# A change to a kernel

A Trainium2 kernel in raw Bass for eight cores. Each change is traced through the code before it is run; then its result is given, and at the end why.

## The inputs

From the reference program:

~~~python
D_MODEL = 1024
BATCH = 8
SEQ = 2048
DEPTH = 1
D_LRU = D_MODEL // 2
LRU_BLOCKS = 8
LRU_BW = D_LRU // LRU_BLOCKS
LRU_C = 8.0
CONV_WIDTH = 4
N_HEADS = 8
HEAD_DIM = 64
KV_GROUPS = 2
HEADS_PER_GROUP = N_HEADS // KV_GROUPS
D_ATT = N_HEADS * HEAD_DIM
D_KV = KV_GROUPS * HEAD_DIM
CMP_LEN = 32
CMP_STRIDE = 16
CMP_HID = 256
SEL_BLOCK = 64
SEL_TOPK = 8
WINDOW = 512
Q_BLOCK = 128
N_BRANCH = 3
FORCED_SCORE = 1.0e4
EPS = 1e-6
NEG = -1e30
SPLIT_SIZES = (D_LRU, D_LRU, D_ATT, D_KV, D_KV, D_KV, D_KV, D_KV, D_KV, D_ATT, N_HEADS * N_BRANCH)
D_IN = 2 * D_LRU + 2 * D_ATT + 6 * D_KV + N_HEADS * N_BRANCH
D_CAT = D_LRU + D_ATT
def setup_inputs(seed: int = 0) -> dict:
    key = jax.random.key(seed)
    ks = jax.random.split(key, 24)
    def nrm(k, shape, scale):
        return jax.random.normal(k, shape, jnp.float32) * scale
    a0 = jax.random.uniform(ks[9], (DEPTH, D_LRU), jnp.float32, 0.9, 0.999)
    return {
        "x": nrm(ks[0], (BATCH, SEQ, D_MODEL), 1.0),
        "norm_g": 1.0 + nrm(ks[1], (DEPTH, D_MODEL), 0.02),
        "w_in": nrm(ks[2], (DEPTH, D_MODEL, D_IN), D_MODEL ** -0.5),
        "conv_w": nrm(ks[3], (DEPTH, CONV_WIDTH, D_LRU), CONV_WIDTH ** -0.5),
        "conv_b": nrm(ks[4], (DEPTH, D_LRU), 0.01),
        "lru_wa": nrm(ks[5], (DEPTH, LRU_BLOCKS, LRU_BW, LRU_BW), LRU_BW ** -0.5),
        "lru_ba": nrm(ks[6], (DEPTH, D_LRU), 0.01),
        "lru_wi": nrm(ks[7], (DEPTH, LRU_BLOCKS, LRU_BW, LRU_BW), LRU_BW ** -0.5),
        "lru_bi": nrm(ks[8], (DEPTH, D_LRU), 0.01),
        "lru_lambda": jnp.log(a0) - jnp.log1p(-a0),
        "q_norm_g": 1.0 + nrm(ks[10], (DEPTH, HEAD_DIM), 0.02),
        "kc_norm_g": 1.0 + nrm(ks[11], (DEPTH, HEAD_DIM), 0.02),
        "ks_norm_g": 1.0 + nrm(ks[12], (DEPTH, HEAD_DIM), 0.02),
        "kw_norm_g": 1.0 + nrm(ks[13], (DEPTH, HEAD_DIM), 0.02),
        "cmp_pos": nrm(ks[14], (DEPTH, CMP_LEN, HEAD_DIM), 0.1),
        "cmp_k_w1": nrm(ks[15], (DEPTH, CMP_LEN * HEAD_DIM, CMP_HID), (CMP_LEN * HEAD_DIM) ** -0.5),
        "cmp_k_w2": nrm(ks[16], (DEPTH, CMP_HID, HEAD_DIM), CMP_HID ** -0.5),
        "cmp_v_w1": nrm(ks[17], (DEPTH, CMP_LEN * HEAD_DIM, CMP_HID), (CMP_LEN * HEAD_DIM) ** -0.5),
        "cmp_v_w2": nrm(ks[18], (DEPTH, CMP_HID, HEAD_DIM), CMP_HID ** -0.5),
        "w_out": nrm(ks[19], (DEPTH, D_CAT, D_MODEL), D_CAT ** -0.5),
    }
~~~

## The kernel

This version passes the check below. Parts that the changes do not touch are left out, as marked.

~~~python
import numpy as np
import ml_dtypes
from contextlib import ExitStack
import concourse.bass as bass
import concourse.mybir as mybir
from concourse.bass_utils import run_bass_kernel_spmd
F32 = mybir.dt.float32
BF16 = mybir.dt.bfloat16
AF = mybir.ActivationFunctionType
ALU = mybir.AluOpType
S = 2048
D = 1024
DIN = 2840
NEGM = -240000.0
EPS = 1e-6
BF = ml_dtypes.bfloat16
def slopes():
    return [2.0 ** (-(h + 1)) for h in range(8)]
def host_consts():
    c = {}
    ident = np.eye(128, dtype=np.float32)
    blockones = np.kron(np.eye(2), np.ones((64, 64))).astype(np.float32)
    ones = np.ones((128, 128), np.float32)
    c["cb"] = np.concatenate([ident, blockones, ones], axis=1).astype(BF)
    cs = np.arange(127) * 16
    ce = cs + 32
    ss = np.arange(32) * 64
    se = ss + 64
    ov = np.clip(np.minimum(ce[:, None], se[None, :]) - np.maximum(cs[:, None], ss[None, :]), 0, None) / 32.0
    vck = np.zeros((128, 2, 97), np.float32)
    vck[:127, :, 64] = 1.0
    vck[:127, :, 65:] = ov[:, None, :]
    c["vck"] = vck.reshape(128, 194).astype(BF)
    k = np.arange(S)
    krs = np.zeros((64, S), np.float32)
    krs[0] = 1.0
    krs[1] = k % 128
    krs[2] = k // 128
    krs[3] = 1.0
    krs[32:] = k[None, :] // 64 == np.arange(32)[:, None]
    c["krs"] = krs.astype(BF)
    n = np.arange(254) % 127
    krc = np.zeros((20, 254), np.float32)
    krc[0] = 1.0
    krc[1] = 16.0 * (n % 8) + 31.0
    krc[2] = n // 8
    krc[3] = 1.0
    krc[4:] = n[None, :] // 8 == np.arange(16)[:, None]
    c["krc"] = krc.astype(BF)
    qrows = np.zeros((2, 32, 16, 4, 128), np.float32)
    for h, sl in enumerate(slopes()):
        g, j = h // 4, h % 4
        qrows[g, 0, :, j, :] = -8.0 * sl * np.arange(128)
        qrows[g, 1, :, j, :] = 8.0 * sl
        qrows[g, 2, :, j, :] = 8.0 * sl * 128.0
        qrows[g, 3, :, j, :] = -8.0 * sl * 128.0 * np.arange(16)[:, None]
        for m_ in range(16):
            qrows[g, 4 + m_, :m_, j, :] = NEGM
    c["qrows"] = qrows.reshape(2, 32, 4 * S).astype(BF)
    A = np.zeros((128, 16, 32), np.float32)
    Bm = np.zeros((128, 16, 32), np.float32)
    for tt in range(16):
        tpos = tt * 128 + np.arange(128)
        cur = (tpos // 64)[:, None]
        m = np.arange(32)[None, :]
        forced = (m == 0) | (m == cur) | (m == cur - 1)
        A[:, tt, :] = np.where(forced, 0.0, np.where(m <= cur, 1.0, 0.0))
        Bm[:, tt, :] = np.where(forced, 1.0e4, np.where(m <= cur, 0.0, -1.0))
    c["cf"] = np.concatenate([A.reshape(128, 512), Bm.reshape(128, 512)], axis=1).astype(np.float32)
    return c
CF_A, CF_B = 0, 512
CF_W = 1024
V_G, V_CW, V_CB, V_BA, V_BI, V_LAM, V_GQ, V_GKS, V_GKW, V_GKC, V_CV = 0, 8, 24, 28, 32, 36, 40, 41, 42, 43, 44
V_W = 46
class Sig:
    def __init__(self, nc, es, name, step=1):
        self.sem = es.enter_context(nc.semaphore(name))
        self.step = step
    def to(self, n):
        return self.sem, n * self.step
def proj_jobs():
    jobs = []
    for tg in range(4):
        jobs += [("x", c, tg) for c in range(4)]
        if tg:
            jobs += [("ks", 0, tg - 1), ("kw", 0, tg - 1)]
        if tg == 2:
            jobs += [("kc", kv, t_) for t_ in (0, 1) for kv in (0, 1)] + [("tv", i, 0) for i in range(4)]
        if tg == 3:
            jobs += [("kc", kv, t_) for t_ in (2, 3) for kv in (0, 1)] + [("tv", i, 0) for i in range(4, 8)]
    jobs += [("ks", 0, 3), ("kw", 0, 3)] + [("tv", i, 0) for i in range(8, 16)]
    jobs += [("z", c, tg) for tg in range(4) for c in range(4)]
    jobs += [("q", p, tg) for tg in (3, 0, 1, 2) for p in range(4)]
    jobs += [("tz", i, 0) for i in range(16)]
    return jobs
def tensor_order():
    o = [("SQ", 0, kc) for kc in range(8)]
    for tg in range(4):
        last = tg == 3
        gates = [("GA", c, tg) for c in range(4)]
        sq = [] if last else [("SQ", tg + 1, kc) for kc in range(8)]
        if tg == 0:
            o += [("MM", "x", 0, 0), ("MM", "x", 1, 0)] + sq[0:2] + [("MM", "x", 2, 0)] + sq[2:4] + [("MM", "x", 3, 0)] + sq[4:8] + gates
            continue
        o += [("MM", "x", c, tg) for c in range(4)]
        o += [("MM", "ks", 0, tg - 1), ("MM", "kw", 0, tg - 1), ("NS", "ks", 0, tg - 1), ("NS", "kw", 0, tg - 1)] + sq
        if tg == 1:
            o += gates
        else:
            for n, (kv, t_) in enumerate([(kv, t_) for t_ in (2 * tg - 4, 2 * tg - 3) for kv in (0, 1)]):
                o += [("MM", "kc", kv, t_), gates[n]]
            o += [("MM", "tv", 4 * (tg - 2) + i, 0) for i in range(4)]
    o += [("MM", "ks", 0, 3), ("MM", "kw", 0, 3), ("NS", "ks", 0, 3), ("NS", "kw", 0, 3)]
    o += [("MM", "tv", i, 0) for i in range(8, 16)]
    o += [("MM", "z", c, tg) for tg in range(4) for c in range(4)]
    o += [("C0",), ("C1",), ("C2",)]
    qs = [(p, tg) for tg in (3, 0, 1, 2) for p in range(4)]
    for n, (p, tg) in enumerate(qs):
        o.append(("MM", "q", p, tg))
        if n == 1:
            o.append(("C3",))
        if n >= 2:
            o.append(("NS", "q") + qs[n - 2])
        if n == 5:
            o.append(("C4",))
    o += [("MM", "tz", 0, 0), ("NS", "q") + qs[14], ("MM", "tz", 1, 0), ("NS", "q") + qs[15]]
    o += [("MM", "tz", i, 0) for i in range(2, 16)]
    return o
def scalar_order():
    o = [("SQ", 0, kc) for kc in range(8)] + [("RS", 0), ("CC",)]
    sq = [("SQ", 1, kc) for kc in range(8)]
    o += [("BA", 0, 0), ("BA", 1, 0)] + sq[0:2] + [("BA", 2, 0)] + sq[2:4] + [("BA", 3, 0)] + sq[4:8] + [("RS", 1)]
    o += [("SI", c, 0) for c in range(4)]
    for tg in range(1, 5):
        p = tg - 1
        if tg < 4:
            o += [("EA", 0, p), ("EA", 1, p), ("BA", 0, tg), ("EA", 2, p), ("EA", 3, p), ("BA", 1, tg), ("LN", 0, p), ("BA", 2, tg), ("LN", 1, p),
                  ("BA", 3, tg), ("LN", 2, p), ("LN", 3, p)]
        else:
            o += [("EA", c, p) for c in range(4)] + [("LN", c, p) for c in range(4)]
        o += [("NS", "ks", 0, p), ("NS", "kw", 0, p), ("NR", "ks", 0, p), ("NR", "kw", 0, p)]
        if tg < 3:
            o += [("SQ", tg + 1, kc) for kc in range(8)] + [("RS", tg + 1)]
        if tg == 1:
            o += [("SI", c, tg) for c in range(4)]
        elif tg < 4:
            for c, (kv, t_) in enumerate([(kv, t_) for t_ in (2 * tg - 4, 2 * tg - 3) for kv in (0, 1)]):
                o += [("KC", kv, t_), ("SI", c, tg)]
    o += [("ZS", c, tg) for tg in range(4) for c in range(4)] + [("C1",), ("C2",), ("C3",)]
    qs = [(p, tg) for tg in (3, 0, 1, 2) for p in range(4)]
    for n in range(18):
        if n < 16:
            o.append(("NS", "q") + qs[n])
        if n >= 2:
            o.append(("NR", "q") + qs[n - 2])
        if n == 5:
            o.append(("C4",))
    o += [("TZ", i) for i in range(16)]
    return o
def vector_order():
    o = [("XB", 0)] + [("CV", c, 0) for c in range(4)] + [("XB", 1)]
    for tg in range(1, 5):
        p = tg - 1
        o += [("A2", c, p) for c in range(4)]
        if tg < 4:
            o += [("CV", 0, tg), ("CV", 1, tg), ("SC", 0, p), ("CV", 2, tg), ("SC", 1, p), ("CV", 3, tg), ("SC", 2, p), ("SC", 3, p)]
        else:
            o += [("SC", c, p) for c in range(4)]
        o += [("NR", "ks", 0, p), ("NR", "kw", 0, p)]
        if tg < 3:
            o.append(("XB", tg + 1))
        if tg in (2, 3):
            o += [("KC", kv, t_) for t_ in (2 * tg - 4, 2 * tg - 3) for kv in (0, 1)]
            o += [("TV", 4 * (tg - 2) + i) for i in range(4)]
    o += [("TV", i) for i in range(8, 16)] + [("C0",)]
    qs = [(p, tg) for tg in (3, 0, 1, 2) for p in range(4)]
    for n in range(2, 18):
        o.append(("NR", "q") + qs[n - 2])
        if n == 5:
            o.append(("C4",))
    return o
def gpsimd_order():
    o = [("W", 0), ("XC", 0, 0), ("W", 3)] + [("XC", c, 0) for c in range(1, 4)] + [("IX", c, 0) for c in range(4)]
    for tg in range(1, 5):
        for c in range(4):
            if tg < 4:
                o.append(("XC", c, tg))
            o.append(("U", c, tg - 1))
        if tg == 1:
            o += [("W", 5), ("W", 1)]
        if tg < 4:
            o += [("IX", c, tg) for c in range(4)]
        if tg == 3:
            o.append(("W", 2))
    o += [("W1",), ("W", 4)]
    o += [("ZM", c, tg) for tg in range(4) for c in range(4)]
    return o
LAG = 4
N_PT = 6
N_T = 7
QORDER = [15, 0, 14, 1, 13, 2, 12, 3, 11, 4, 10, 5, 9, 6, 8, 7]
def attn_units():
    units, grp = [], 0
    seq = [("c", 0), ("c", 1), ("w", 0), ("s", 0)]
    for r in range(1, 16):
        seq.append(("w", r))
        if r + 1 < 16:
            seq.append(("c", r + 1))
        seq.append(("s", r))
    for kind, pos in seq:
        i = QORDER[pos]
        if kind == "c":
            mine = [dict(kt=0, mask="cmp")]
        elif kind == "w":
            mine = [dict(kt=kt, mask="atri" if kt == i - 4 else "diag" if kt == i else None) for kt in range(max(0, i - 4), i + 1)]
        else:
            mine = [dict(kt=kt, mask="diag" if kt == i else None) for kt in range(i + 1)]
        grp += 1
        for k, u in enumerate(mine):
            u.update(kind=kind, i=i, pos=pos, grp=grp, first=(k == 0), last=(k == len(mine) - 1), idx=len(units))
            units.append(u)
    return units
def attn_slots(units):
    slots, due, fill = [], {}, []
    n_units = len(units)
    def at(t, *items):
        due.setdefault(t, []).extend(items)
    ready, freed = set(), set()
    owner = {u["grp"]: (u["pos"], u["kind"]) for u in units}
    t = s_n = pv_n = om_from = 0
    while pv_n < n_units or due or fill:
        for item in sorted(due.pop(t, []), key=lambda e: e[0] != "TK"):
            if item[0] == "OMS":
                fill += [("OM", item[1], h, kc) for h in range(2) for kc in range(8)]
            else:
                slots.append(item)
                if item[0] == "ST":
                    ready.add(item[1])
                elif item[0] == "ADD":
                    freed.add((item[1], "cws"[item[2]]))
        u = units[s_n] if s_n < n_units and s_n - pv_n <= LAG else None
        held = u is None or (u["kind"] == "s" and u["first"] and u["pos"] not in ready)
        if not held:
            slots.append(("S", u))
            slots.append(("E", u))
            if u["mask"]:
                slots.append(("M", u))
            s_n += 1
        pv = units[pv_n] if pv_n < n_units and (pv_n < s_n - LAG or (held and pv_n < s_n)) else None
        if pv and pv["last"] and pv["grp"] > N_T and owner[pv["grp"] - N_T] not in freed:
            pv = None
        for k in range(4 if pv is None or pv["first"] else 1):
            if fill and t >= om_from:
                om = fill.pop(0)
                slots.append(om)
                if om[3] == 7:
                    slots.append(("OE", om[1], om[2]))
                    om_from = t + 3
                    if om[2] == 1 and om[1] + 2 < 16:
                        at(t + 4, ("XL", om[1] + 2))
        if pv:
            pv_n += 1
            slots.append(("PV", pv))
            if pv["last"]:
                slots.append(("NV", pv))
                p = pv["pos"]
                if pv["kind"] == "c":
                    at(t + 1, ("TK", p))
                    at(t + 4, ("ST", p))
                elif pv["kind"] == "w":
                    at(t + 1, ("ADD", p, 0))
                else:
                    at(t + 1, ("ADD", p, 1))
                    at(t + 2, ("ADD", p, 2))
                    at(t + 5, ("TR", p))
                    at(t + 7, ("OMS", p))
        t += 1
    return slots
def build():
    nc = bass.Bass("TRN2", target_bir_lowering=False)
    es = ExitStack()
    with es:
        def din(name, shape, dt=F32):
            return nc.dram_tensor(name, list(shape), dt, kind="ExternalInput").ap()
        xT = din("xT", [D, S])
        xn = din("xn", [S, D])
        w_in = din("w_in", [D, DIN])
        w_out = din("w_out", [D, D])
# ... lines 289 to 302 left out
        y = nc.dram_tensor("y", [S, D], F32, kind="ExternalOutput").ap()
        def sb(name, shape, dt):
            return es.enter_context(nc.sbuf_tensor(name, list(shape), dt))
# ... lines 306 to 312 left out
        SG = sb("SG", [128, 16 * 24], F32)
# ... lines 314 to 327 left out
        TB = sb("TB", [128, 2240], BF16)
        PSA = es.enter_context(nc.psum_tensor("ps", [128, 4096], F32))
        PS = [PSA[:, i * 512:(i + 1) * 512] for i in range(8)]
# ... lines 331 to 336 left out
        Y = [A1[:, i * 2048:(i + 1) * 2048] for i in range(4)]
        Yhead = A1[:, 0:8192].rearrange("p (c g t) -> p c g t", c=4, g=4)[:, :, 1:4, 0:3]
        XC = [scr[:, 1024 + k * 512:1536 + k * 512] for k in range(4)]
        IT = [T0[:, k * 512:(k + 1) * 512] for k in range(2)]
        RT = [catT[:, 4 * S + k * 1024:4 * S + (k + 1) * 1024].bitcast(F32) for k in range(4)]
        MT = [catT[:, 6 * S + k * 1024:6 * S + (k + 1) * 1024].bitcast(F32) for k in range(4)]
# ... lines 343 to 355 left out
        WBUF = {0: (0, 1), 3: (1, 1), 1: (2, 1), 5: (3, 1), 2: (0, 2), 4: (1, 2)}
        WCOL = {"x": 0, "z": 1, "q": 2, "kc": 3, "ks": 3, "kw": 3, "tz": 4, "tv": 5}
# ... lines 358 to 360 left out
        SQC = scr[0:64, 2048:2302]
        KCR = T0[0:64, 0:254]
        w_outb = A2[:, 0:8192].rearrange("p (kc c) -> p kc c", kc=8)
        PT = [A2[:, 8192 + r * 1024:8192 + (r + 1) * 1024] for r in range(N_PT)]
        TR = [A3[:, k * 512:(k + 1) * 512] for k in range(N_T)]
# ... lines 366 to 368 left out
        SB = [PSA[:, 0:1024], PSA[:, 1024:2048]]
        OB = PSA[:, 2048:3072]
        OBc = OB.rearrange("p (g x) -> p g x", g=2)[:, :, 0:388].rearrange("p g (j c) -> p g j c", j=4)
        OBv = OB.rearrange("p (g x) -> p g x", g=2)[:, :, 0:260].rearrange("p g (j c) -> p g j c", j=4)
        PP = PS[6]
        MB = PS[7]
# ... lines 375 to 382 left out
        LO, HI = slice(0, 64), slice(64, 128)
        def tgs(tg):
            return slice(tg * 512, (tg + 1) * 512)
        jobs = proj_jobs()
        pj_at = {j: n + 1 for n, j in enumerate(jobs)}
        units = attn_units()
        aslots = attn_slots(units)
        n_units = len(units)
        NORMS = [("ks", 0, tg) if k == 0 else ("kw", 0, tg) for tg in range(4) for k in range(2)]
        NORMS += [("q", p, tg) for tg in (3, 0, 1, 2) for p in range(4)]
        norm_at = {j: n + 1 for n, j in enumerate(NORMS)}
        sq_at = {}
        for o in tensor_order():
            if o[0] in ("SQ", "NS"):
                sq_at[o[1:]] = len(sq_at) + 1
        def m_of(c, tg):
            return 4 * tg + c + 1
        def z_of(c, tg):
            return 4 * tg + c + 1
        def conv_of(m):
            return 3 * m if m <= 4 else 4 * m - 4
        def norm_bank(m):
            return 6 if m <= 8 else 4 + m % 2
        def norm_t2(m):
            return T2[:, 512:1024] if m <= 8 else T2[:, (m % 2) * 512:(m % 2 + 1) * 512]
        def sig(name, step=1):
            return Sig(nc, es, name, step)
# ... lines 410 to 463 left out
        a_vc = sig("a_vc")
        a_nln = sig("a_nln")
        a_nrs = sig("a_nrs")
        v_nm = sig("v_nm")
        v_tv = sig("v_tv")
        a_sz = sig("a_sz")
# ... lines 470 to 485 left out
        v_oe = sig("v_oe")
        ev_of = {(u["pos"], u["kind"]): u["grp"] for u in units}
        mk_at = {}
        for u in units:
            if u["mask"]:
                mk_at[u["idx"]] = len(mk_at) + 1
        sel_at = {s[1]: k + 1 for k, s in enumerate([s for s in aslots if s[0] == "ST"])}
        tr_at = {s[1]: k + 1 for k, s in enumerate([s for s in aslots if s[0] == "TR"])}
        ad_at = {s[1:]: k + 1 for k, s in enumerate([s for s in aslots if s[0] == "ADD"])}
        oe_at = {s[1:]: k + 1 for k, s in enumerate([s for s in aslots if s[0] == "OE"])}
        BRANCH = {"c": 0, "s": 1, "w": 2}
        def t_of(pos, kind):
            return TR[(ev_of[(pos, kind)] - 1) % N_T]
        def t_free(n):
            pos, kind = [k for k, v in ev_of.items() if v == n - N_T][0]
            return g_ad.to(ad_at[(pos, "cws".index(kind))])
        def tensor_program(pe):
            pe.wait_ge(*d_c.to(1))
            seen_w, seen_x = set(), 0
            for o in tensor_order():
                if o[0] == "SQ":
                    tg, kc = o[1:]
                    n = sq_at[(tg, kc)]
                    if kc == 0 and tg:
                        pe.wait_ge(*a_rs.to(2 * tg - 1))
                    pe.matmul(PS[7], ones, T1[:, (n % 2) * 512:(n % 2 + 1) * 512], start=(kc == 0), stop=(kc == 7))._wait_ge(*a_sq.to(n)).then_inc(p_sq.sem, 1)
                elif o[0] == "MM":
                    kind, i, tg = o[1:]
                    gi = WCOL[kind]
                    b, fill = WBUF[gi]
                    if gi not in seen_w:
                        seen_w.add(gi)
                        pe.wait_ge(*d_w[b].to(fill))
                    need = 8 * (i // 4 + 1) if kind in ("tv", "tz") else 8 * (tg + 1)
                    if need > seen_x:
                        seen_x = need
                        pe.wait_ge(*v_xb.to(need))
                    n = pj_at[o[1:]]
                    if n > 4:
                        pk, pi, ptg = jobs[n - 5]
                        if pk == "x":
                            pe.wait_ge(*v_cv.to(conv_of(m_of(pi, ptg))))
                        elif pk == "z":
                            pe.wait_ge(*a_zs.to(z_of(pi, ptg)))
                        elif pk == "kc":
                            pe.wait_ge(*v_kc2.to(2 * (2 * ptg + pi) + 2))
                            pe.wait_ge(*a_kc2.to(2 * (2 * ptg + pi) + 2))
                        elif pk == "tz":
                            pe.wait_ge(*a_sz.to(pi + 1))
                        elif pk == "tv":
                            pe.wait_ge(*v_tv.to(2 * pi + 2))
                        else:
                            pe.wait_ge(*v_nm.to(norm_at[(pk, pi, ptg)]))
                    bank = PS[(n - 1) % 4]
                    if kind in ("tv", "tz"):
                        cols = 280 if kind == "tv" else 512
                        wv = wst[b][:, 0:8 * cols].rearrange("p (kc c) -> p kc c", kc=8)
                        for kc in range(8):
                            mm = pe.matmul(bank[:, 0:cols], xb[kc][:, i * 128:(i + 1) * 128], wv[:, kc, :], start=(kc == 0), stop=(kc == 7))
                    else:
                        off = {"x": i * 128, "z": i * 128, "q": i * 128, "kc": i * 128, "ks": 256, "kw": 384}[kind]
                        wv = wst[b].rearrange("p (kc c) -> p kc c", kc=8)
                        for kc in range(8):
                            mm = pe.matmul(bank, wv[:, kc, off:off + 128], xb[kc][:, tgs(tg)], start=(kc == 0), stop=(kc == 7))
                    mm.then_inc(p_pj.sem, 1)
                elif o[0] == "GA":
                    c, tg = o[1:]
                    m = m_of(c, tg)
                    if m == 1:
                        pe.wait_ge(*d_cp.to(1))
                    else:
                        pe.wait_ge(*a_ga.to(m - 1))
                    pe.matmul(PS[4], wab[:, c * 128:(c + 1) * 128], XC[m % 4], start=True, stop=True)._wait_ge(*g_xc.to(m)).then_inc(p_ga.sem, 1)
                    if m > 1:
                        pe.wait_ge(*a_gi.to(m - 1))
                    pe.matmul(PS[5], wib[:, c * 128:(c + 1) * 128], XC[m % 4], start=True, stop=True).then_inc(p_gi.sem, 1)
                elif o[0] == "NS":
                    m, n = norm_at[o[1:]], sq_at[o[1:]]
                    if m in (9, 10):
                        pe.wait_ge(*a_gi.to(16))
                        pe.wait_ge(*a_hid.to(4))
                    elif m > 10:
                        pe.wait_ge(*a_nln.to(m - 2))
                    elif m > 1:
                        pe.wait_ge(*a_nln.to(m - 1))
                    pe.matmul(PS[norm_bank(m)], blockones, T1[:, (n % 2) * 512:(n % 2 + 1) * 512], start=True, stop=True)._wait_ge(*a_sq.to(n)).then_inc(p_sq.sem, 1)
                elif o[0] == "C0":
                    pe.wait_ge(*d_w1.to(1))
                    pe.wait_ge(*a_rs.to(7))
                    for kv in range(2):
                        for half in range(2):
                            for c in range(16):
                                mm = pe.matmul(PS[7][:, 400 + kv * 2 + half:401 + kv * 2 + half], w1_[kv][:, c, half * 128:(half + 1) * 128],
                                               posb[:, c:c + 1], start=(c == 0), stop=(c == 15))
                    mm.then_inc(p_bp.sem, 1)
                elif o[0] in ("C1", "C2"):
                    kv = 0 if o[0] == "C1" else 1
                    if kv == 0:
                        pe.wait_ge(*a_nln.to(8))
                        pe.wait_ge(*v_kc2.to(16))
                        pe.wait_ge(*a_kc2.to(16))
                    else:
                        pe.wait_ge(*a_gi.to(16))
                    hid = PS[6 - kv]
                    for g in range(2):
                        for half in range(2):
                            o0 = (half * 2 + g) * 127
                            for c in range(16):
                                mm = pe.matmul(hid[:, o0:o0 + 127], w1_[kv][:, c, half * 128:(half + 1) * 128],
                                               KB2[kv][g][:, c % 8, c // 8:c // 8 + 127], start=(c == 0), stop=(c == 15))
                    mm.then_inc(p_hid.sem, 1)
                elif o[0] == "C3":
                    pe.wait_ge(*v_bp.to(1))
                    pe.wait_ge(*a_hid.to(2))
                    for g in range(2):
                        for half in range(2):
                            mm = pe.matmul(PS[7][0:64, g * 127:(g + 1) * 127], w2_[0][:, half, :],
                                           hidT[:, half * 254 + g * 127:half * 254 + (g + 1) * 127], start=(half == 0), stop=(half == 1))
                    mm.then_inc(p_kc2.sem, 1)
                    pe.wait_ge(*a_hid.to(4))
                    for g in range(2):
                        for half in range(2):
                            mm = pe.matmul(PS[6][0:127, 256 + g * 64:256 + (g + 1) * 64],
                                           hidT[:, 508 + half * 254 + g * 127:508 + half * 254 + (g + 1) * 127], w2_[1][:, half, :],
                                           start=(half == 0), stop=(half == 1))
                    mm.then_inc(p_vc2.sem, 1)
                elif o[0] == "C4":
                    pe.wait_ge(*a_vc.to(1))
                    pe.matmul(PS[6][0:64, 0:254], blockones[0:64, 0:64], SQC, start=True, stop=True)._wait_ge(*a_kcs.to(1)).then_inc(p_kcn.sem, 1)
            pe.wait_ge(*a_sz.to(16))
            pe.wait_ge(*a_nln.to(24))
            pe.wait_ge(*a_kcr.to(1))
            pe.wait_ge(*d_qe.to(1))
            pe.wait_ge(*d_ke.to(1))
            pe.wait_ge(*d_kx.to(1))
            pe.wait_ge(*d_kcr.to(1))
            pe.wait_ge(*v_kc.to(1))
            pe.wait_ge(*a_vc.to(1))
            pe.wait_ge(*v_tv.to(32))
            seen_q = set()
            mb_free = v_kc.to(1)
            om_n = 0
            for s in aslots:
                if s[0] == "S":
                    u = s[1]
                    i, kt, kind = u["i"], u["kt"], u["kind"]
                    bank = SB[u["idx"] % 2]
                    qc = slice(i * 512, (i + 1) * 512)
                    if i // 4 not in seen_q:
                        seen_q.add(i // 4)
                        pe.wait_ge(*d_qx[i // 4].to(1))
                    if kind == "s" and u["first"]:
                        pe.wait_ge(*v_selc.to(2 * sel_at[u["pos"]]))
                    if u["idx"] >= 2:
                        pe.wait_ge(*a_e.to(u["idx"] - 1))
                    for g in range(2):
                        o = bank[:, g * 512:(g + 1) * 512]
                        if kind == "c":
                            mm = pe.matmul(o[0:127, :], Kc[0:84, g * 127:(g + 1) * 127], Qg[g][0:84, qc], start=True, stop=True)
                        elif kind == "w":
                            mm = pe.matmul(o, Kt[2 + g][0:68, kt * 128:(kt + 1) * 128], Qg[g][0:68, qc], start=True, stop=True)
                        else:
                            mm = pe.matmul(o, Kt[g][:, kt * 128:(kt + 1) * 128], Qg[g][:, qc], start=True, stop=True)
                    mm.then_inc(p_s.sem, 1)
                elif s[0] == "PV":
                    u = s[1]
                    P = PT[u["idx"] % N_PT]
                    if u["first"] and u["grp"] > 1:
                        pe.wait_ge(*v_ob.to(u["grp"] - 1))
                    if u["mask"]:
                        pe.wait_ge(*g_mk.to(mk_at[u["idx"]]))
                    else:
                        pe.wait_ge(*a_e.to(u["idx"] + 1))
                    for g in range(2):
                        for j in range(4):
                            c0 = (g * 4 + j) * 128
                            if u["kind"] == "c":
                                mm = pe.matmul(OB[:, g * 512 + j * 97:g * 512 + (j + 1) * 97], P[0:127, c0:c0 + 128],
                                               vctok[0:127, g * 97:(g + 1) * 97], start=(j == 0), stop=True, skip_group_check=True)
                            else:
                                mm = pe.matmul(OB[:, g * 512 + j * 65:g * 512 + (j + 1) * 65], P[:, c0:c0 + 128],
                                               vtok_v[:, 0 if u["kind"] == "s" else 1, u["kt"], g, :], start=(u["first"] and j == 0), stop=u["last"],
                                               skip_group_check=True)
                    if u["last"]:
                        mm.then_inc(p_pv.sem, 1)
                elif s[0] == "ST":
                    n = sel_at[s[1]]
                    pe.wait_ge(*mb_free)
                    pe.wait_ge(*v_sel.to(2 * n))
                    pe.transpose(MBt, selt[:, (n % 2) * 128:(n % 2 + 1) * 128], ident).then_inc(p_selT.sem, 1)
                    mb_free = v_selc.to(2 * n)
                elif s[0] == "TR":
                    pos = s[1]
                    pe.wait_ge(*mb_free)
                    pe.wait_ge(*g_ad.to(ad_at[(pos, 2)]))
                    for c in range(4):
                        mm = pe.transpose(MBc[:, c * 128:(c + 1) * 128], cattm[pos % 2][:, c * 128:(c + 1) * 128], ident)
                    mm.then_inc(p_tr.sem, 1)
                    mb_free = v_tr.to(pos + 1)
                elif s[0] == "OM":
                    pos, h, kc = s[1:]
                    i = QORDER[pos]
                    if kc == 0:
                        if om_n == 0:
                            pe.wait_ge(*d_wo.to(1))
                        else:
                            pe.wait_ge(*v_oe.to(om_n))
                        om_n += 1
                    if kc == 4 and h == 0:
                        pe.wait_ge(*v_tr.to(pos + 1))
                    if kc < 4:
                        lhs = catT[:, kc * S + i * 128:kc * S + (i + 1) * 128]
                    else:
                        lhs = catn[pos % 3][:, (kc - 4) * 128:(kc - 3) * 128]
                    mm = pe.matmul(PP, lhs, w_outb[:, kc, h * 512:(h + 1) * 512], start=(kc == 0), stop=(kc == 7))
                    if kc == 7:
                        mm.then_inc(p_om.sem, 1)
        def scalar_program(act):
            for o in scalar_order():
                if o[0] == "SQ":
                    tg, kc = o[1:]
                    n = sq_at[(tg, kc)]
                    act.wait_ge(*d_x[tg % 2][kc].to(tg // 2 + 1))
                    if n > 2:
                        act.wait_ge(*p_sq.to(n - 2))
                    act.activation(T1[:, (n % 2) * 512:(n % 2 + 1) * 512], Xs[tg % 2][kc], AF.Square).then_inc(a_sq.sem, 1)
                elif o[0] == "RS":
                    tg = o[1]
                    if tg == 0:
                        act.wait_ge(*d_v.to(1))
                    else:
                        act.wait_ge(*v_xb.to(8 * tg))
                    act.activation(rstd, PS[7], AF.Ln, bias=eps_ap, scale=1.0 / D)._wait_ge(*p_sq.to(sq_at[(tg, 7)])).then_inc(a_rs.sem, 1)
                    act.activation(rstd, rstd, AF.Exp, scale=-0.5)._wait_ge(*a_rs.to(2 * tg + 1)).then_inc(a_rs.sem, 1)
                elif o[0] == "CC":
                    act.activation(small[:, 0:4], vt[:, V_LAM:V_LAM + 4], AF.Exp, scale=-1.0).then_inc(a_cc.sem, 1)
                    act.activation(small[:, 0:4], small[:, 0:4], AF.Ln, bias=one_ap, scale=1.0)._wait_ge(*a_cc.to(1)).then_inc(a_cc.sem, 1)
                elif o[0] == "BA":
                    c, tg = o[1:]
                    j = 3 if tg else 0
                    act.activation(Y[c][:, tg * 512 + j:(tg + 1) * 512], PS[(pj_at[("x", c, tg)] - 1) % 4][:, j:512], AF.Identity,
                                   bias=vt[:, V_CB + c:V_CB + c + 1], scale=vt[:, V_CW + c * 4 + 3:V_CW + c * 4 + 4])._wait_ge(
                        *p_pj.to(pj_at[("x", c, tg)])).then_inc(a_ba.sem, 1)
                elif o[0] == "SI":
                    c, tg = o[1:]
                    m = m_of(c, tg)
                    if m > 4:
                        act.wait_ge(*v_sc.to(m - 4))
                    act.activation(RT[c], PS[4], AF.Sigmoid, bias=vt[:, V_BA + c:V_BA + c + 1], scale=1.0)._wait_ge(*p_ga.to(m)).then_inc(a_ga.sem, 1)
                    if m > 2:
                        act.wait_ge(*g_ix.to(m - 2))
                    act.activation(IT[m % 2], PS[5], AF.Sigmoid, bias=vt[:, V_BI + c:V_BI + c + 1], scale=1.0)._wait_ge(*p_gi.to(m)).then_inc(a_gi.sem, 1)
                elif o[0] == "EA":
                    c, tg = o[1:]
                    m = m_of(c, tg)
                    if m == 1:
                        act.wait_ge(*v_cc.to(1))
                    act.activation(RT[c], RT[c], AF.Exp, scale=small[:, c:c + 1])._wait_ge(*a_ga.to(m)).then_inc(a_ea.sem, 1)
                elif o[0] == "LN":
                    c, tg = o[1:]
                    m = m_of(c, tg)
                    act.activation(MT[c], MT[c], AF.Ln, bias=one_ap, scale=-1.0)._wait_ge(*v_a2.to(m)).then_inc(a_ln.sem, 1)
                    act.activation(MT[c], MT[c], AF.Exp, scale=0.5)._wait_ge(*a_ln.to(m)).then_inc(a_mul.sem, 1)
                elif o[0] == "KC":
# ... lines 750 to 754 left out
                    for l in range(2):
                        act.activation(KB2[kv][1][l * 64:(l + 1) * 64, :, tg * 32:(tg + 1) * 32], src[:, l], AF.Copy).then_inc(a_kc2.sem, 1)
                elif o[0] == "NS":
                    n = sq_at[o[1:]]
                    act.wait_ge(*p_pj.to(pj_at[o[1:]]))
                    act.activation(T1[:, (n % 2) * 512:(n % 2 + 1) * 512], PS[(pj_at[o[1:]] - 1) % 4], AF.Square)._wait_ge(*p_sq.to(n - 2)).then_inc(a_sq.sem, 1)
                elif o[0] == "NR":
                    m, n = norm_at[o[1:]], sq_at[o[1:]]
                    t2 = norm_t2(m)
                    if m > 10:
                        act.wait_ge(*v_nm.to(m - 2))
                    elif m > 8:
                        act.wait_ge(*v_nm.to(8))
                        act.wait_ge(*v_xb.to(32))
                    elif m > 1:
                        act.wait_ge(*v_nm.to(m - 1))
                    act.activation(t2, PS[norm_bank(m)], AF.Ln, bias=eps_ap, scale=1.0 / 64)._wait_ge(*p_sq.to(n)).then_inc(a_nln.sem, 1)
                    act.activation(t2, t2, AF.Exp, scale=-0.5)._wait_ge(*a_nln.to(m)).then_inc(a_nrs.sem, 1)
                elif o[0] == "ZS":
                    c, tg = o[1:]
                    m, n = z_of(c, tg), pj_at[("z", c, tg)]
                    act.wait_ge(*(g_zm.to(m - 2) if m > 2 else g_ix.to(16)))
                    act.activation(IT[m % 2], PS[(n - 1) % 4], AF.Silu)._wait_ge(*p_pj.to(n)).then_inc(a_zs.sem, 1)
                elif o[0] in ("C1", "C2"):
                    kv = 0 if o[0] == "C1" else 1
                    act.wait_ge(*p_hid.to(kv + 1))
                    act.wait_ge(*v_bp.to(1))
                    for half in range(2):
                        act.activation(hidT[:, kv * 508 + half * 254:kv * 508 + (half + 1) * 254], PS[6 - kv][:, half * 254:(half + 1) * 254],
                                       AF.Silu, bias=small[:, 4 + kv * 2 + half:5 + kv * 2 + half], scale=1.0).then_inc(a_hid.sem, 1)
                elif o[0] == "C3":
                    act.wait_ge(*d_cf.to(1))
                    act.activation(SQC, PS[7][0:64, 0:254], AF.Square)._wait_ge(*p_kc2.to(1)).then_inc(a_kcs.sem, 1)
                    act.activation(vctok[0:127, :].rearrange("p (g x) -> p g x", g=2)[:, :, 0:64],
                                   PS[6][0:127, 256:384].rearrange("p (g d) -> p g d", g=2), AF.Copy)._wait_ge(*p_vc2.to(1)).then_inc(a_vc.sem, 1)
                elif o[0] == "C4":
                    act.wait_ge(*g_zm.to(16))
                    act.activation(KCR, PS[6][0:64, 0:254], AF.Ln, bias=eps_ap[0:64, :], scale=1.0 / 64)._wait_ge(*p_kcn.to(1)).then_inc(a_kcr.sem, 1)
                    act.activation(KCR, KCR, AF.Exp, scale=-0.5)._wait_ge(*a_kcr.to(1)).then_inc(a_kcr.sem, 1)
                elif o[0] == "TZ":
                    i = o[1]
                    n = pj_at[("tz", i, 0)]
                    if i == 0:
                        act.wait_ge(*p_hid.to(2))
# ... lines 799 to 805 left out
        def vector_program(dve):
            dve.wait_ge(*d_v.to(1))
            dve.tensor_copy(Yhead, vt[:, V_CB:V_CB + 4].unsqueeze(2).unsqueeze(3).to_broadcast([128, 4, 3, 3])).then_inc(v_y0.sem, 1)
            for o in vector_order():
# ... lines 810 to 816 left out
                elif o[0] == "CV":
                    c, tg = o[1:]
                    m = m_of(c, tg)
                    P = PS[(pj_at[("x", c, tg)] - 1) % 4]
                    lo, hi = tg * 512, (tg + 1) * 512
                    n = conv_of(m - 1)
                    def cw(k):
                        return vt[:, V_CW + c * 4 + k:V_CW + c * 4 + k + 1]
# ... lines 825 to 858 left out
                elif o[0] == "TV":
                    i = o[1]
                    n = pj_at[("tv", i, 0)]
                    P = PS[(n - 1) % 4]
# ... lines 863 to 867 left out
                elif o[0] == "NR":
# ... lines 869 to 873 left out
                    if kind == "q":
# ... lines 875 to 877 left out
                        dve.scalar_tensor_tensor(qd, P.rearrange("p (a t) -> p a t", a=4), vt[:, gcol:gcol + 1],
                                                 t2.rearrange("p (a t) -> p a t", a=4), ALU.mult, ALU.mult).then_inc(v_nm.sem, 1)
                    else:
                        dve.scalar_tensor_tensor(Kt[0 if kind == "ks" else 2][:, tgs(tg)], P, vt[:, gcol:gcol + 1], t2, ALU.mult, ALU.mult).then_inc(v_nm.sem, 1)
                elif o[0] == "C0":
                    dve.tensor_copy(small_bp, PS[7][:, 400:404])._wait_ge(*p_bp.to(1)).then_inc(v_bp.sem, 1)
                elif o[0] == "C4":
# ... lines 885 to 887 left out
            for s in aslots:
                if s[0] == "NV":
                    u = s[1]
                    n, pos, kind, i = u["grp"], u["pos"], u["kind"], u["i"]
                    T = t_of(pos, kind).rearrange("p (g j d) -> p g j d", g=2, j=4)
                    O = OBc if kind == "c" else OBv
# ... lines 894 to 934 left out
                elif s[0] == "OE":
                    n = oe_at[s[1:]]
                    pos, h = s[1:]
                    X = xre[pos % 2][:, h * 512:(h + 1) * 512]
                    dve.wait_ge(*d_xre[pos % 2].to(pos // 2 + 1))
                    dve.tensor_tensor(X, X, PP, ALU.add)._wait_ge(*p_om.to(n)).then_inc(v_oe.sem, 1)
        def gpsimd_program(pool):
# ... lines 942 to 945 left out
            for o in gpsimd_order():
# ... lines 947 to 978 left out
                elif o[0] == "ZM":
# ... lines 980 to 982 left out
                    pool.tensor_tensor(catT[:, c * S + tg * 512:c * S + (tg + 1) * 512], Y[c][:, tgs(tg)], IT[m % 2], ALU.mult)._wait_ge(*a_zs.to(m)).then_inc(g_zm.sem, 1)
            pool.dma_start(out=w_outb, in_=w_out.rearrange("(kc p) c -> p kc c", p=128))._wait_ge(*p_pj.to(len(jobs))).then_inc(d_wo.sem, 16)
            for s in aslots:
                if s[0] == "M":
# ... lines 987 to 996 left out
                elif s[0] == "ADD":
                    pos, k = s[1:]
                    i = QORDER[pos]
                    if k == 0:
                        T = t_of(pos, "w")
                        pool.tensor_tensor(T, T, t_of(pos, "c"), ALU.add)._wait_ge(*v_ob.to(ev_of[(pos, "w")])).then_inc(g_ad.sem, 1)
                    elif k == 1:
                        T = t_of(pos, "s")
# ... lines 1005 to 1011 left out
        def sync_program(sp):
# ... lines 1013 to 1028 left out
            sp.dma_start(out=Kt[3][64:68, :], in_=krs_d[0:4, :]).then_inc(d_ke.sem, 16)
            sp.wait_ge(*v_nm.to(8))
            for b in (0, 2):
                sp.dma_start(out=Kt[b + 1][LO, :], in_=Kt[b][HI, :]).then_inc(d_km.sem, 16)
# ... lines 1033 to 1036 left out
            sp.dma_start(out=Qg[1][64:96, :], in_=qrows_d[1]).then_inc(d_qe.sem, 16)
            for n, tg in enumerate((3, 0, 1, 2)):
                qc = slice(tg * 2048, (tg + 1) * 2048)
                sp.wait_ge(*v_nm.to(8 + 4 * (n + 1)))
                sp.dma_start(out=Qg[1][LO, qc], in_=Qg[0][HI, qc]).then_inc(d_qm[tg].sem, 16)
                sp.wait_ge(*d_qm[tg].to(1))
                sp.dma_start(out=Qg[0][64:96, qc], in_=qrows_d[0][:, qc]).then_inc(d_qx[tg].sem, 16)
            sp.wait_ge(*p_vc2.to(1))
            def load_x(pos):
                i = QORDER[pos]
                if pos >= 2:
                    sp.wait_ge(*d_ost[pos % 2].to(pos // 2))
                sp.dma_start(out=xre[pos % 2], in_=xn[i * 128:(i + 1) * 128, :]).then_inc(d_xre[pos % 2].sem, 16)
# ... lines 1050 to 1066 left out
def prep_shared(inp):
# ... lines 1068 to 1081 left out
    for col, name in ((V_GQ, "q_norm_g"), (V_GKS, "ks_norm_g"), (V_GKW, "kw_norm_g"), (V_GKC, "kc_norm_g")):
        vec[:, col] = np.tile(inp[name][0], 2)
# ... lines 1084 to 1102 left out
def kernel(**inputs):
# ... lines 1104 to 1107 left out
    for b in range(8):
        mm = dict(shared)
        mm["xT"] = np.ascontiguousarray(inp["x"][b].T, dtype=np.float32)
        mm["xn"] = np.ascontiguousarray(inp["x"][b], dtype=np.float32)
        in_maps.append(mm)
    res = run_bass_kernel_spmd(nc, in_maps, core_ids=list(range(8)))
    out = np.stack([np.asarray(r["y"]) for r in res.results], axis=0)
    return out.astype(np.float32)
~~~

## The check

Each version is built for the chip and then run in the instruction-level simulator with its race detector on. The run must end, and the outputs must be finite and agree with the reference within bounds. A version can fail by a data race, a semaphore race, a deadlock, NaN or inf, wrong values, a read of memory that it has not written, or a refusal by the build. The simulator fills memory that was never written with NaN and refuses most reads of bytes that still belong to an earlier tile. The race detector takes semaphore waits and drains, with what follows from them, as order. Queue order serves between TensorE's matmuls and transposes, except in the row-tile case below; on another engine it does not order a compute instruction's write after an earlier compute instruction's read, whatever the distance. It also counts as data races, when nothing orders them, two engines on one PSUM bank and 32-partition quadrant, reads included; two matmuls from different row tiles of one tiling mode into one bank and quadrant; and two Pool instructions in which different Q7 cores both read or both write the same 16 partitions, the cores being counted from each operand's start partition. A wait on an engine's compute instruction covers its earlier compute instructions. Most reads of SBUF or PSUM bytes last written under another tensor's name are refused, padding included.

## Change 1, to the kernel above

~~~diff
--- before.py
+++ after.py
@@ -90,8 +90,8 @@
             jobs += [("kc", kv, t_) for t_ in (2, 3) for kv in (0, 1)] + [("tv", i, 0) for i in range(4, 8)]
     jobs += [("ks", 0, 3), ("kw", 0, 3)] + [("tv", i, 0) for i in range(8, 16)]
     jobs += [("z", c, tg) for tg in range(4) for c in range(4)]
+    jobs += [("tz", i, 0) for i in range(16)]
     jobs += [("q", p, tg) for tg in (3, 0, 1, 2) for p in range(4)]
-    jobs += [("tz", i, 0) for i in range(16)]
     return jobs
 def tensor_order():
     o = [("SQ", 0, kc) for kc in range(8)]
@@ -113,18 +113,16 @@
     o += [("MM", "ks", 0, 3), ("MM", "kw", 0, 3), ("NS", "ks", 0, 3), ("NS", "kw", 0, 3)]
     o += [("MM", "tv", i, 0) for i in range(8, 16)]
     o += [("MM", "z", c, tg) for tg in range(4) for c in range(4)]
-    o += [("C0",), ("C1",), ("C2",)]
+    o += [("C0",), ("C1",), ("C2",), ("MM", "tz", 0, 0), ("MM", "tz", 1, 0), ("C3",)]
+    o += [("MM", "tz", i, 0) for i in range(2, 16)]
     qs = [(p, tg) for tg in (3, 0, 1, 2) for p in range(4)]
-    for n, (p, tg) in enumerate(qs):
-        o.append(("MM", "q", p, tg))
-        if n == 1:
-            o.append(("C3",))
+    for n in range(18):
+        if n < 16:
+            o.append(("MM", "q") + qs[n])
         if n >= 2:
             o.append(("NS", "q") + qs[n - 2])
         if n == 5:
             o.append(("C4",))
-    o += [("MM", "tz", 0, 0), ("NS", "q") + qs[14], ("MM", "tz", 1, 0), ("NS", "q") + qs[15]]
-    o += [("MM", "tz", i, 0) for i in range(2, 16)]
     return o
 def scalar_order():
     o = [("SQ", 0, kc) for kc in range(8)] + [("RS", 0), ("CC",)]
@@ -146,7 +144,7 @@
         elif tg < 4:
             for c, (kv, t_) in enumerate([(kv, t_) for t_ in (2 * tg - 4, 2 * tg - 3) for kv in (0, 1)]):
                 o += [("KC", kv, t_), ("SI", c, tg)]
-    o += [("ZS", c, tg) for tg in range(4) for c in range(4)] + [("C1",), ("C2",), ("C3",)]
+    o += [("ZS", c, tg) for tg in range(4) for c in range(4)] + [("C1",), ("C2",)] + [("TZ", i) for i in range(16)] + [("C3",)]
     qs = [(p, tg) for tg in (3, 0, 1, 2) for p in range(4)]
     for n in range(18):
         if n < 16:
@@ -155,7 +153,6 @@
             o.append(("NR", "q") + qs[n - 2])
         if n == 5:
             o.append(("C4",))
-    o += [("TZ", i) for i in range(16)]
     return o
 def vector_order():
     o = [("XB", 0)] + [("CV", c, 0) for c in range(4)] + [("XB", 1)]
@@ -613,7 +610,7 @@
                     pe.wait_ge(*a_vc.to(1))
                     pe.matmul(PS[6][0:64, 0:254], blockones[0:64, 0:64], SQC, start=True, stop=True)._wait_ge(*a_kcs.to(1)).then_inc(p_kcn.sem, 1)
             pe.wait_ge(*a_sz.to(16))
-            pe.wait_ge(*a_nln.to(24))
+            pe.wait_ge(*v_nm.to(24))
             pe.wait_ge(*a_kcr.to(1))
             pe.wait_ge(*d_qe.to(1))
             pe.wait_ge(*d_ke.to(1))
~~~

### Trace

1. The diff by hunk.
 - `proj_jobs`: 16 `tz` jobs move ahead of 16 `q` jobs. This touches `pj_at`, banks 0-3 and `p_pj` values.
 - `tensor_order`: after C2 come `tz 0`, `tz 1`, C3, `tz 2..15`, then 18 trips of q, NS and C4.
 - `scalar_order`, two hunks: TZ 0..15 move from the end to between C2 and C3. This touches `a_sz`, the TZ destination, and the times of `a_kcs` and `a_vc`.
 - `tensor_program`: `a_nln.to(24)` becomes `v_nm.to(24)` before attention.

2. Job numbers. x 16, ks and kw 8, kc 8, tv 16 and z 16 make 64. So tz is 65..80 and q is 81..96. `p_pj` counts in issue order, so issue must match `jobs`. The tensor list gives tz 0, 1, then 2..15, then `qs[0..15]`, with q in the order tg 3, 0, 1, 2. It matches, and `len(jobs)` stays 96.

3. Bank reuse: `pk, pi, ptg = jobs[n - 5]` is job n-4, the previous user of bank (n-1)%4.
 - n=65 (tz 0, bank 0): job 61 is z(0,3), wait `a_zs.to(13)`.
 - n=68: job 64 is z(3,3), `a_zs.to(16)`.
 - n=69 (tz 4): job 65, `a_sz.to(1)`.
 - n=81 (q 0): job 77 is tz 12, `a_sz.to(13)`; n=84 takes `a_sz.to(16)`.
 - n=85 (q 4): job 81, `v_nm.to(9)`; n=96: job 92 is q 11, `v_nm.to(20)`.

 Every branch names the last reader. For q banks the scalar Square also reads; its `a_sq` feeds the NS matmul on the same TensorE queue, issued earlier, so that read is ordered too.

4. Can tensor and scalar deadlock around C3? Tensor C3 waits for `v_bp.to(1)`, `a_hid.to(2)` and `a_hid.to(4)`. Scalar C1 and C2 give those four before any TZ, needing `p_hid` 1 and 2 from matmuls that precede tz 0. TZ 0 then needs job 65, issued before tensor C3. Tensor tz 4 needs `a_sz.to(1)`, available. Scalar C3 follows TZ 15 and needs `p_kc2` and `p_vc2`, both incremented before tz 2. No cycle. Scalar C3's `d_cf.to(1)` was already waited for ahead of all q work, so that requirement does not move ahead of any q result.

5. The q loop. Trip 0: MM q 0. Trip 2: MM q 2, NS q 0. Trip 5: MM q 5, NS q 3, C4. Trip 15: MM q 15, NS q 13. Trips 16 and 17: NS q 14 and q 15 only. Scalar trip 5 is NS q 5, NR q 3, C4. At trip 4, MM q 4 needs vector NR q 0; tensor issued NS q 0 in trip 2, and scalar runs its NR in its trip 2 after squaring q 2, whose MM was already issued. Tensor C4 needs `a_vc` and `a_kcs`, from scalar C3 before NS q 0. Scalar C4 needs `g_zm.to(16)`; Pool ZM depends on `a_zs` only in the lines shown. It progresses. `sq_at` keeps its numbering, since SQ and NS keep their relative order, so T1 parity and `p_sq.to(n - 2)` stand.

6. Weights. tz uses WBUF (1, 2) and q uses (0, 2). Both have their own `d_w[b].to(fill)` wait on first use through `seen_w`. Pool issues W 2 at tg 3, and W 4 before ZM, so neither fill lies behind a tz or q result in the printed order. The body of W is left out; its refill concerns the earlier kc/ks/kw and x users, whose numbers are below 65 and unmoved. xb: `need` is at most 32, already passed by tv 15.

7. PSUM 4-7. NS m=9 goes to bank 5, which held C2's hidden product; `a_hid.to(4)` and `a_gi.to(16)` guard it. m=10 goes to bank 4; m>10 waits `a_nln.to(m - 2)`. C3 writes bank 7 after `v_bp` and bank 6 after `a_hid.to(4)`. C4's write to bank 6 waits for `a_vc.to(1)`. TZ touches only banks 0-3. Nothing new overlaps.

8. The changed wait. NORMS has 8 + 16 = 24 entries, so `v_nm` reaches 24. The first S writes banks 0 and 1, and the next unit 2 and 3. The last q jobs 93..96 occupy banks 0..3, read by vector NR: `v_nm.to(24)` covers those reads on the in-order vector queue, where the wait on the last instruction covers earlier ones. OB spans banks 4 and 5, read by scalar `Ln` of m=23 and 24, formerly ordered by `a_nln.to(24)`. Is that order lost? Vector NR consumes `t2`, and scalar's `Exp` on `t2` waits `_wait_ge(*a_nln.to(m))`. The vector wait itself lies in left-out lines 869-873; a correct read of `t2` requires one on `a_nrs.to(m)`, whose 24th implies the 24th `Ln`. Scalar's last squares of banks 0-3 are ordered through `a_sq` into NS. tz reads are closed by `a_sz.to(16)`, still present.

9. TZ's destination. Lines 799-805 are left out, so its address is not visible. The printed `if i == 0: act.wait_ge(*p_hid.to(2))` shows what frees it: the C1 and C2 matmuls, which read `w1_` and `KB2`. That value is already reached at the new place, because scalar C2 waits `p_hid.to(2)`. Two events formerly preceding TZ on scalar no longer do: `p_vc2.to(1)` (tensor reads of `hidT`, `w2_`) and `g_zm.to(16)` (Pool reads of `Y`, `IT`). A destination over those bytes would race at TZ 0 and 1, or against ZM. No printed line puts it there, and the only guard written for TZ names `p_hid`. This stays an unseen risk, not a finding.

10. Work after the loops. Pool's load of `w_outb` into A2 waits `p_pj.to(len(jobs))`, now the q 15 matmul; all tz matmuls precede it on the in-order TensorE queue, so every xb read is over. Scalar's first E waits on an S that follows all of these. SP waits `v_nm` in steps of 4 up to 24, then `p_vc2.to(1)`; the latter cannot be blocked by TZ. Consumers of the gated z run in attention, and the first S is already behind `a_sz.to(16)`.

11. Forecast. Job numbers, bank waits and the C3 ordering all agree, and the reordered loops have no cycle. The riskiest access is the earlier TZ write, closed as far as printed by `p_hid.to(2)`; the next is S and PV over the final q and norm banks, closed by `v_nm.to(24)`. Should it fail, a data race on TZ's hidden destination would be the likeliest form. A pass is expected.

Verdict before the run: it passes the check (chance of passing: 83 in 100).

### Result

The version passed the check. It also gave the right result on a Trainium2 chip.

## Why change 1 passed

A near version failed with a data race:

~~~text
PsumBankConflict: PSUM bank conflict (core 0): PE WRITE(ps) and the earlier DVE READ(ps) both use PSUM bank 2, partitions 0-31, and nothing orders them: the earlier instruction is DVE instruction #199 and engine PE is only synchronized with DVE instructions through #198.
[cut]
~~~

From that version to this one:

~~~diff
--- before.py
+++ after.py
@@ -611,5 +611,5 @@
                     pe.matmul(PS[6][0:64, 0:254], blockones[0:64, 0:64], SQC, start=True, stop=True)._wait_ge(*a_kcs.to(1)).then_inc(p_kcn.sem, 1)
             pe.wait_ge(*a_sz.to(16))
-            pe.wait_ge(*a_nln.to(24))
+            pe.wait_ge(*v_nm.to(24))
             pe.wait_ge(*a_kcr.to(1))
             pe.wait_ge(*d_qe.to(1))
~~~

The easiest break was the handover of banks 0-3 to attention. With q last, jobs 93..96 leave q results in banks 0..3, and vector NR reads them as norms m=21..24. Attention's first S writes banks 0 and 1, the second writes 2 and 3, and `if u["idx"] >= 2` gives neither an `a_e` wait. `pe.wait_ge(*v_nm.to(24))` orders all four reads before them.

The near version differs only in that line. Its `a_nln.to(24)` proves the scalar `Ln` of m=24, which ran after `act.wait_ge(*v_nm.to(m - 2))`, that is `v_nm` 22. Banks 0 and 1 were therefore safe, but bank 2 (job 95, m=23) was not. The message agrees: PE writes bank 2, synchronized only through DVE #198. That #199 is NR m=23 is likely, not named.

In the starting kernel tz came last: tz 3 (job 84) waited `v_nm.to(24)` for job 80, and `a_sz.to(16)` covered the tz reads.

The deciding rule, from the check's text and the PSUM page, is that two engines must not share a bank and quadrant unordered, reads included.

The trace in hindsight. Step 8 decided it: it placed jobs 93..96 in banks 0..3 and closed their reads with `v_nm.to(24)`.

Step 9 is false in "Two events formerly preceding TZ on scalar no longer do": TZ also formerly followed `d_cf.to(1)`, `p_kc2.to(1)`, `p_kcn.to(1)` and `v_nm.to(22)`.

Step 8's argument for banks 4 and 5 leaned on left-out vector lines, though S of unit 2 waits `a_e.to(1)` before the first PV, and E, whose lines are left out, would follow every `Ln` on the scalar queue if it comes after the `scalar_order()` loop, as the slot loops of the other compute engines come after theirs. Steps 5, 6, 9 and 10 also touched left-out lines: ZM, W, TZ's destination, E. The pass settles the doubt about TZ's destination for the checker, and the chip gave the right result.

To carry over. When reordering jobs changes which one last uses a PSUM bank, recompute the wait before the next phase: it must cover the last reader of each bank, and a wait on another engine that lags that reader by two items leaves the last two banks open.
